# One helper for the accumulator and PSUM bank of each adaLN modulation sum

A Trainium2 kernel in raw Bass, reviewed for correctness before it was run.

## The reference

~~~python
import math
import jax, jax.numpy as jnp
from jax import lax
import numpy as np
D_MODEL = 1024
BATCH = 1
SEQ = 1024
DEPTH = 1
GLA_HEADS = 4
GLA_DK = 64
GLA_DV = 128
GLA_RANK = 16
GLA_TAU = 16.0
GLA_CHUNK = 16
DIFF_HEADS = 4
DIFF_DH = 64
DIFF_DV = 2 * DIFF_DH
Q_BLOCK = 128
ALIBI_MAX_BIAS = 8.0
D_FF = 2816
EPS = 1e-6
N_BRANCH = 2
N_MOD = 9
GLA_KW = GLA_HEADS * GLA_DK
GLA_VW = GLA_HEADS * GLA_DV
DIFF_QW = DIFF_HEADS * 2 * DIFF_DH
DIFF_VW = DIFF_HEADS * DIFF_DV
IN_SIZES = (GLA_KW, GLA_KW, GLA_VW, GLA_VW, GLA_RANK, DIFF_QW, DIFF_QW, DIFF_VW, N_BRANCH * D_MODEL)
IN_COLS = GLA_KW * 2 + GLA_VW * 2 + GLA_RANK + DIFF_QW * 2 + DIFF_VW + N_BRANCH * D_MODEL
kernel_name = "hybrid_gla_diffattn_macaron_adaln"
def split_points(sizes):
    pts, acc = [], 0
    for s in sizes[:-1]:
        acc += s
        pts.append(acc)
    return pts
def rmsnorm(x, g):
    xf = x.astype(jnp.float32)
    y = xf * lax.rsqrt(jnp.mean(xf * xf, axis=-1, keepdims=True) + EPS)
    return (y * g.astype(jnp.float32)).astype(x.dtype)
def modulate(xn, shift, scale):
    return xn * (1.0 + scale[:, None, :]) + shift[:, None, :]
def swiglu(x, w_in, w_out):
    g, u = jnp.split(x @ w_in, 2, axis=-1)
    return (jax.nn.silu(g) * u) @ w_out
def gla(q, k, v, a_low, w2, b2):
    B, S, _ = q.shape
    C = GLA_CHUNK
    N = S // C
    f32 = jnp.float32
    log_a = jax.nn.log_sigmoid((a_low @ w2 + b2).astype(f32)) / GLA_TAU
    def chunks(t, d):
        return t.reshape(B, N, C, GLA_HEADS, d).transpose(0, 3, 1, 2, 4).astype(f32)
    qc = chunks(q, GLA_DK) * (GLA_DK ** -0.5)
    kc = chunks(k, GLA_DK)
    vc = chunks(v, GLA_DV)
    b = jnp.cumsum(chunks(log_a, GLA_DK), axis=3)
    b_last = b[:, :, :, -1:, :]
    causal = jnp.tril(jnp.ones((C, C), dtype=bool))
    diff = b[:, :, :, :, None, :] - b[:, :, :, None, :, :]
    decay = jnp.exp(jnp.where(causal[:, :, None], diff, -jnp.inf))
    scores = jnp.einsum('bhntk,bhnsk,bhntsk->bhnts', qc, kc, decay)
    o_intra = jnp.einsum('bhnts,bhnsv->bhntv', scores, vc)
    kv = jnp.einsum('bhnck,bhncv->nbhkv', kc * jnp.exp(b_last - b), vc)
    chunk_decay = jnp.exp(b_last[:, :, :, 0, :]).transpose(2, 0, 1, 3)
    def step(state, inp):
        dec, kvn = inp
        return dec[..., None] * state + kvn, state
    s0 = jnp.zeros((B, GLA_HEADS, GLA_DK, GLA_DV), f32)
    _, s_prev = lax.scan(step, s0, (chunk_decay, kv))
    o_inter = jnp.einsum('bhnck,nbhkv->bhncv', qc * jnp.exp(b), s_prev)
    o = o_intra + o_inter
    return o.transpose(0, 2, 3, 1, 4).reshape(B, S, GLA_HEADS, GLA_DV).astype(v.dtype)
def diff_attention(q, k, v, lq1, lk1, lq2, lk2, lam_init):
    B, S, _ = q.shape
    H = DIFF_HEADS
    f32 = jnp.float32
    q = q.reshape(B, S, H, 2, DIFF_DH).transpose(0, 2, 3, 1, 4) * (DIFF_DH ** -0.5)
    k = k.reshape(B, S, H, 2, DIFF_DH).transpose(0, 2, 3, 1, 4)
    v = v.reshape(B, S, H, DIFF_DV).transpose(0, 2, 1, 3)
    lam = (jnp.exp(jnp.sum(lq1.astype(f32) * lk1.astype(f32)))
           - jnp.exp(jnp.sum(lq2.astype(f32) * lk2.astype(f32))) + lam_init)
    slopes = jnp.exp2(-ALIBI_MAX_BIAS * jnp.arange(1, H + 1, dtype=f32) / H)
    NB = S // Q_BLOCK
    qb = q.reshape(B, H, 2, NB, Q_BLOCK, DIFF_DH).transpose(3, 0, 1, 2, 4, 5)
    kpos = jnp.arange(S)
    def block(args):
        qi, i = args
        qpos = i * Q_BLOCK + jnp.arange(Q_BLOCK)
        rel = (qpos[:, None] - kpos[None, :]).astype(f32)
        s = jnp.einsum('bhiqd,bhikd->bhiqk', qi, k).astype(f32)
        s = s - slopes[None, :, None, None, None] * rel
        s = jnp.where(rel >= 0, s, -jnp.inf)
        p = jax.nn.softmax(s, axis=-1)
        a = p[:, :, 0] - lam * p[:, :, 1]
        return jnp.einsum('bhqk,bhkv->bhqv', a.astype(v.dtype), v)
    o = lax.map(block, (qb, jnp.arange(NB)))
    return o.transpose(1, 0, 3, 2, 4).reshape(B, S, H, DIFF_DV)
def token_mixer(u, w_in, gla_alpha_w2, gla_alpha_b, gla_head_norm,
                diff_lq1, diff_lk1, diff_lq2, diff_lk2, diff_head_norm,
                w_branch_a, w_branch_b, w_out, lam_init):
    B, S, _ = u.shape
    proj = u @ w_in
    gq, gk, gv, gr, ga, dq, dk, dv, gates = jnp.split(proj, split_points(IN_SIZES), axis=-1)
    ya = gla(gq, gk, gv, ga, gla_alpha_w2, gla_alpha_b)
    ya = rmsnorm(ya, gla_head_norm) * jax.nn.silu(gr).reshape(B, S, GLA_HEADS, GLA_DV)
    ya = ya.reshape(B, S, GLA_VW) @ w_branch_a
    yb = diff_attention(dq, dk, dv, diff_lq1, diff_lk1, diff_lq2, diff_lk2, lam_init)
    yb = rmsnorm(yb, diff_head_norm) * (1.0 - lam_init)
    yb = yb.reshape(B, S, DIFF_VW) @ w_branch_b
    g_a, g_b = jnp.split(jax.nn.sigmoid(gates), N_BRANCH, axis=-1)
    return (g_a * ya + g_b * yb) @ w_out
def setup_inputs(seed: int = 0) -> dict:
    key = jax.random.key(seed)
    ks = jax.random.split(key, 24)
    L, D = DEPTH, D_MODEL
    nrm = jax.random.normal
    def gain(k, n):
        return 1.0 + 0.02 * nrm(k, (L, n), jnp.float32)
    return {
        "x": nrm(ks[0], (BATCH, SEQ, D), jnp.float32),
        "c": nrm(ks[1], (BATCH, D), jnp.float32),
        "w_ada": nrm(ks[2], (L, D, N_MOD * D), jnp.float32) * (0.5 * D ** -0.5),
        "b_ada": 0.02 * nrm(ks[3], (L, N_MOD * D), jnp.float32),
        "ffn1_norm": gain(ks[4], D),
        "ffn1_w_in": nrm(ks[5], (L, D, 2 * D_FF), jnp.float32) * D ** -0.5,
        "ffn1_w_out": nrm(ks[6], (L, D_FF, D), jnp.float32) * D_FF ** -0.5,
        "mix_norm": gain(ks[7], D),
        "w_in": nrm(ks[8], (L, D, IN_COLS), jnp.float32) * D ** -0.5,
        "gla_alpha_w2": nrm(ks[9], (L, GLA_RANK, GLA_KW), jnp.float32) * GLA_RANK ** -0.5,
        "gla_alpha_b": 0.1 * nrm(ks[10], (L, GLA_KW), jnp.float32),
        "gla_head_norm": gain(ks[11], GLA_DV),
        "diff_lq1": 0.1 * nrm(ks[12], (L, DIFF_DH), jnp.float32),
        "diff_lk1": 0.1 * nrm(ks[13], (L, DIFF_DH), jnp.float32),
        "diff_lq2": 0.1 * nrm(ks[14], (L, DIFF_DH), jnp.float32),
        "diff_lk2": 0.1 * nrm(ks[15], (L, DIFF_DH), jnp.float32),
        "diff_head_norm": gain(ks[16], DIFF_DV),
        "w_branch_a": nrm(ks[17], (L, GLA_VW, D), jnp.float32) * GLA_VW ** -0.5,
        "w_branch_b": nrm(ks[18], (L, DIFF_VW, D), jnp.float32) * DIFF_VW ** -0.5,
        "w_out": nrm(ks[19], (L, D, D), jnp.float32) * D ** -0.5,
        "ffn2_norm": gain(ks[20], D),
        "ffn2_w_in": nrm(ks[21], (L, D, 2 * D_FF), jnp.float32) * D ** -0.5,
        "ffn2_w_out": nrm(ks[22], (L, D_FF, D), jnp.float32) * D_FF ** -0.5,
        "final_norm": 1.0 + 0.02 * nrm(ks[23], (D,), jnp.float32),
    }
def reference(x, c, w_ada, b_ada, ffn1_norm, ffn1_w_in, ffn1_w_out, mix_norm, w_in,
              gla_alpha_w2, gla_alpha_b, gla_head_norm, diff_lq1, diff_lk1, diff_lq2,
              diff_lk2, diff_head_norm, w_branch_a, w_branch_b, w_out, ffn2_norm,
              ffn2_w_in, ffn2_w_out, final_norm):
    h = x
    c_act = jax.nn.silu(c)
    for l in range(DEPTH):
        lam_init = 0.8 - 0.6 * math.exp(-0.3 * l)
        mod = c_act @ w_ada[l] + b_ada[l]
        (sh1, sc1, gt1, sh2, sc2, gt2, sh3, sc3, gt3) = jnp.split(mod, N_MOD, axis=-1)
        u = modulate(rmsnorm(h, ffn1_norm[l]), sh1, sc1)
        h = h + 0.5 * gt1[:, None, :] * swiglu(u, ffn1_w_in[l], ffn1_w_out[l])
        u = modulate(rmsnorm(h, mix_norm[l]), sh2, sc2)
        m = token_mixer(u, w_in[l], gla_alpha_w2[l], gla_alpha_b[l], gla_head_norm[l],
                        diff_lq1[l], diff_lk1[l], diff_lq2[l], diff_lk2[l], diff_head_norm[l],
                        w_branch_a[l], w_branch_b[l], w_out[l], lam_init)
        h = h + gt2[:, None, :] * m
        u = modulate(rmsnorm(h, ffn2_norm[l]), sh3, sc3)
        h = h + 0.5 * gt3[:, None, :] * swiglu(u, ffn2_w_in[l], ffn2_w_out[l])
    return rmsnorm(h, final_norm)
_drawn_inputs = setup_inputs
def setup_inputs(seed=0):
    import zlib
    import numpy as np
    out = dict(_drawn_inputs(seed))
    spreads = {}
    factors = {'b_ada': 2.951,
     'ffn1_norm': 8.0,
     'mix_norm': 8.0,
     'gla_alpha_b': 8.0,
     'gla_head_norm': 23.342,
     'diff_lq1': 7.387,
     'diff_lk1': 3.125,
     'diff_lq2': 64.0,
     'diff_lk2': 6.233,
     'diff_head_norm': 64.0,
     'ffn2_norm': 30.442,
     'final_norm': 8.42}
    for name, (base, spread) in spreads.items():
        noise = np.random.default_rng([zlib.crc32(name.encode()), seed]).standard_normal(out[name].shape)
        drawn = base * np.exp(spread * noise) if base else spread * noise
        out[name] = __import__('jax').numpy.asarray(drawn.astype(out[name].dtype))
    for name, factor in factors.items():
        out[name] = (out[name] * factor).astype(out[name].dtype)
    return out
~~~

## The kernel before

This version passed the check below.

Parts that the change does not touch are left out, as marked.

~~~python
import numpy as np
import concourse.bass as bass
from concourse import mybir
from contextlib import ExitStack
F32 = mybir.dt.float32
F32R = mybir.dt.float32r
I32 = mybir.dt.int32
ALU = mybir.AluOpType
ACT = mybir.ActivationFunctionType
AX = mybir.AxisListType
P = 128
D = 1024
S = 1024
KT = D // P
TT = S // P
HALF = S // 2
D_FF = 2816
FT = D_FF // P
GROUPS = FT // 2
DOWN = 2 * KT
EPS = 1e-6
N_MOD = 9
ADA_FIRST = 3
SLOTS = 3
ADA_SLOTS = 4
FFN_UNITS = 3 * FT
GLA_H, GLA_DK, GLA_DV, GLA_RANK, GLA_TAU = 4, 64, 128, 16, 16.0
DIFF_H, DIFF_DH, DIFF_DV, ALIBI = 4, 64, 128, 8.0
LAM_INIT = 0.2
KW, VW = GLA_H * GLA_DK, GLA_H * GLA_DV
QW, DVW = DIFF_H * 2 * DIFF_DH, DIFF_H * DIFF_DV
C_GQ, C_GK, C_GV, C_GR = 0, KW, 2 * KW, 2 * KW + VW
C_GA = C_GR + VW
C_DQ = C_GA + GLA_RANK
C_DK, C_DV = C_DQ + QW, C_DQ + 2 * QW
C_GATE = C_DV + DVW
CT = KW // P
LEVELS = 7
EC = (LEVELS + 2) * P
U_GA, U_GQ, U_GK, U_GV = 0, 1, 3, 5
U_HEAD, U_BRANCH = 9, 25
U_OUT = U_BRANCH + 24
MIX_UNITS = U_OUT + KT
EARLY = 3
# ... lines 45 to 48 left out
BRANCH_UNIT = {what: U_BRANCH + n for n, what in enumerate(_order)}
MB = FFN_UNITS
BASE = [0, FFN_UNITS + MIX_UNITS]
ROWS = {}
# ... lines 53 to 57 left out
N_ROWS = _n
def build_program(nc, a, out):
    ctx = ExitStack()
    with ctx:
        def sb(name, shape, dt=F32):
            return ctx.enter_context(nc.sbuf_tensor(name, shape, dt))
        def sem(name):
            return ctx.enter_context(nc.semaphore(name))
# ... lines 66 to 86 left out
        ada_raw = far[:, 2 * S:6 * S].rearrange("p (j s) -> p j s", j=ADA_SLOTS)
        ada_acc = far[:, 6 * S:7 * S]
        ada_acc1 = far[:, 0:S]
        x_tile = [far[:, j * S:(j + 1) * S] for j in (0, 7, 8)]
        sq_b = [[w_raw[:, SLOTS - 1, j * HALF:(j + 1) * HALF] for j in (0, 1)]] + \
# ... lines 92 to 141 left out
        h_dram = nc.dram_tensor("h_dram", (P, KT * S), F32).ap()
        o_tile = [far[:, j * S:(j + 1) * S] for j in range(9) if j != 1]
        ps = [ctx.enter_context(nc.psum_tensor(f"ps{i}", [P, HALF], F32)) for i in range(8)]
        def fm(name):
            return vecT[:, ROWS[name][0]:ROWS[name][1]]
        vec_in = sem("vec_in")
        const_ready = sem("const_ready")
# ... lines 149 to 267 left out
        W_IN = [a["ffn1_w_in"][0], a["ffn2_w_in"][0]]
        W_OUT = [a["ffn1_w_out"][0], a["ffn2_w_out"][0]]
# ... lines 270 to 291 left out
        FILL = [("r", 0), ("r", 1), ("q", 0), ("k", 0), ("v", 0), ("v", 1), ("q", 1), ("k", 1)]
        FILL_UNIT = {"r": 0, "q": 1, "k": 2, "v": 3}
        def fill_of(hd, i):
            if hd == DIFF_H - 1 and i >= 2:
                return "gate", i % 2
            return FILL[i]
        def r_unit(hd):
            return U_HEAD + 3 + 4 * hd
        def completes(hd, i):
            return i in ((1, 6, 7) if hd < DIFF_H - 1 else (1, 3, 5, 7))
        def fill_count(hd, i):
            return 5 * hd + sum(not completes(hd, j) for j in range(i + 1))
        def unit_count(hd, i):
            if hd < DIFF_H - 1:
                return MB + r_unit(hd) + {1: 1, 6: 2, 7: 4}[i]
            return MB + r_unit(hd) + (i + 1) // 2
        FIRST = [("k", 0), ("k", 1), ("q", 0), ("q", 1)]
        def first_ready(engine, n):
            if n % 2 == 0:
                engine.wait_ge(first_done, n // 2 + 1)
            else:
                engine.wait_ge(unit_done, MB + U_HEAD + n // 2 + 1)
        def q_scale(hd):
            return 4.0 ** hd
        X_BANK = (0, 1, 4, 5)
        by_half = [(hf, k) for hf in range(2) for k in range(KT)]
        LATE = KT - SLOTS
        SQUARES = [by_half, by_half, [(hf, k) for k in range(LATE) for hf in range(2)] +
                   [(hf, k) for hf in range(2) for k in range(LATE, KT)], by_half]
        FIRST_RSTD = [12, 12, 14, 12]
        def sq_count(n, hf, k):
            return n * 2 * KT + SQUARES[n].index((hf, k)) + 1
        def add_count(n, hf, k):
            return n * 2 * (KT - 1) + [t for t in SQUARES[n] if t[1] > 0].index((hf, k)) + 1
        def half_added(n, hf):
            return add_count(n, hf, KT - 1)
        def piece(n, hf, k):
            return (2 * n + hf) * KT + k
        def out_res(m, hf):
            return 2 * m + hf + 1 if m < LATE else 2 * LATE + hf * SLOTS + m - LATE + 1
        def width(i, cc):
            return min(HALF, (i + 1) * P - cc * HALF)
        def half(hf):
            return slice(hf * HALF, (hf + 1) * HALF)
        def tile(t):
            return slice(t * P, (t + 1) * P)
        def first_halves(x, l):
            return x.rearrange("p (j two r) -> p j two r", two=2, r=P >> (l + 1))[:, :, 0, :]
        def second_halves(x, l):
            return x.rearrange("p (j two r) -> p j two r", two=2, r=P >> (l + 1))[:, :, 1, :]
        def blocks(x, l):
            return x.rearrange("p (j r) -> p j r", r=P >> (l + 1))
        POOL_LEVELS = 6
        def k_products(eng, t, c, levels):
            for l in levels:
                e = first_halves(ed[c][:, l * P:(l + 1) * P], l)
                mult = eng.tensor_tensor(e, e, first_halves(gk[c][:, tile(t)], l), ALU.mult)
            return mult
        def unit0(f, g):
            return BASE[f] + 4 + 6 * (g - 1)
        def gate_unit(f, j, jj):
            if isinstance(j, int) and j < 2:
                return BASE[f] + 2 * j
            return unit0(f, 0) + 3 * (j - jj) + 4 * jj
        @block.sync
        def _(sp):
            def columns(n, slot, w, c):
                if not (isinstance(n, int) and n < SLOTS):
                    sp.wait_ge(w_split, n - SLOTS + 1)
                elif n == SLOTS - 1:
                    sp.wait_ge(sq_used, half_added(0, 1))
                sp.dma_start(w_raw[:, slot, :].rearrange("p (k m) -> p k m", k=KT),
                             w[:, c].rearrange("(k p) m -> p k m", p=P)).then_inc(w_in_sem[slot], 16)
            def rows(n, slot, w, r):
                sp.wait_ge(w_split, n - SLOTS + 1)
                sp.dma_start(w_raw[:, slot, :], w[r, :]).then_inc(w_in_sem[slot], 16)
            def ada(m, k):
                i = m * KT + k
                if not (isinstance(i, int) and i < ADA_SLOTS):
                    sp.wait_ge(ada_used, i - ADA_SLOTS + 1)
                sp.dma_start(ada_raw[:, k % ADA_SLOTS, :],
                             a["w_ada"][0][k * P:(k + 1) * P, bass.ds(m * D, D)]).then_inc(ada_in[k % ADA_SLOTS], 16)
            def pair(f, n, slot, j):
                if not (isinstance(n, int) and n == 0):
                    columns(n, slot % SLOTS, W_IN[f], bass.ds(j * P, P))
                columns(n + 1, (slot + 1) % SLOTS, W_IN[f], bass.ds(D_FF + j * P, P))
            def outs(f, n, slot, g):
                rows(n, slot % SLOTS, W_OUT[f], bass.ds(g * 2 * P, P))
                rows(n + 1, (slot + 1) % SLOTS, W_OUT[f], bass.ds(g * 2 * P + P, P))
            def ffn(f):
                pair(f, BASE[f], 0, 0)
                pair(f, BASE[f] + 2, 2, 1)
                if f == 0:
                    for k in range(KT):
                        ada(2, k)
                def body(g, with_ada):
                    n = unit0(f, g)
                    pair(f, n, 1, 2 * g)
                    if with_ada:
                        for k in range(KT):
                            ada(g + ADA_FIRST - 1, k)
                    outs(f, n + 2, 0, g - 1)
                    pair(f, n + 4, 2, 2 * g + 1)
                first = 1
                if f == 0:
                    first = 1 + N_MOD - ADA_FIRST
                    with sp.Fori(1, first) as g:
                        body(g, True)
                with sp.Fori(first, GROUPS) as g:
                    body(g, False)
                outs(f, unit0(f, GROUPS), 1, GROUPS - 1)
# ... lines 403 to 423 left out
            W = a["w_in"][0]
# ... lines 425 to 459 left out
        def _(pool):
            nc.gpsimd.memset(ident[:], 0.0).then_inc(const_ready, 1)
            nc.gpsimd.memset(ones[:], 1.0).then_inc(const_ready, 1)
            nc.gpsimd.memset(eps_c[:], EPS).then_inc(const_ready, 1)
            pool.wait_ge(const_ready, 3)
# ... lines 465 to 472 left out
            for l in range(LEVELS):
                hb, nb = P >> (l + 1), 1 << l
                e = cum[:, l * P:(l + 1) * P]
                one = blocks(ones[:, 0:P // 2], l)
                select(second_halves(e, l), one, [[2 * hb, nb], [1, hb]], hb, -1, ALU.is_ge)
                select(first_halves(e, l), one, [[-2 * hb, nb], [-1, hb]], 0, 1, ALU.is_gt)
                m = blocks(mask[:, l * P // 2:(l + 1) * P // 2], l)
                select(m, m, [[-2 * hb, nb], [0, hb]], 0, 1, ALU.is_ge)
            select(cum[:, LEVELS * P:(LEVELS + 1) * P], ones[:], [[1, P]], 0, -1, ALU.is_ge)
            select(cum[:, (LEVELS + 1) * P:EC], ones[:], [[-1, P]], 0, 1, ALU.is_gt)
            select(heads2[:, 0:1], heads2[:, 0:1], [[0, 1]], P // 2 - 1, -1, ALU.is_ge)
            select(heads2[:, 1:2], heads2[:, 1:2], [[0, 1]], -P // 2, 1, ALU.is_ge)
# ... lines 485 to 494 left out
            def split_unit(n, slot, loads):
                pool.wait_ge(w_in_sem[slot], 16 * loads)
                if not (isinstance(n, int) and n < SLOTS):
                    pool.wait_ge(unit_done, n - SLOTS + 1)
                pool.sem_inc(w_go, 1)
# ... lines 500 to 504 left out
            def straight(n0, count):
                for n in range(n0, n0 + count):
                    split_unit(n, n % SLOTS, n // SLOTS + 1)
            def adds(n, first=0, last=2 * KT):
                for hf, k in SQUARES[n][first:last]:
                    if k == 0:
                        continue
# ... lines 512 to 565 left out
            nc.gpsimd.iota(bias_b, [[-1, S]], base=S - P, channel_multiplier=1,
                           allow_small_or_imprecise_dtypes=True).then_inc(bias_ready, 1)
            pool.wait_ge(bias_ready, 1)
            nc.gpsimd.tensor_scalar(bias_b, bias_b, -DIFF_DH ** 0.5 * 2.0 ** (-ALIBI / DIFF_H), 0.0, ALU.mult,
# ... lines 570 to 578 left out
        def _(act):
            def h_final(n, hf, k):
# ... lines 581 to 584 left out
                else:
                    act.wait_ge(acc_done, DOWN * ((n // 2 + 1) * GROUPS - 1) + hf * KT + k + 1)
            def squares(n, first, last):
                for hf, k in SQUARES[n][first:last]:
                    h_final(n, hf, k)
                    out_ = rstd[hf]
# ... lines 591 to 596 left out
            def root(n, hf):
# ... lines 598 to 601 left out
                nc.scalar.activation(rstd[hf], rstd[hf], ACT.Exp, scale=-0.5).then_inc(rstd_ready, 1)
            def first_root(n, first=0):
                squares(n, first, FIRST_RSTD[n])
                root(n, 0)
                if n != 2:
                    squares(n, FIRST_RSTD[n], 2 * KT)
            def norm(n):
                for hf, k in by_half:
# ... lines 610 to 616 left out
                    j = piece(n, hf, k)
                    sh = mod[:, 3 * n * KT + k:3 * n * KT + k + 1]
                    act.wait_ge(un_ready, j + 1)
                    nc.scalar.activation(u_hi[:, k, half(hf)], un_b[j % 4], ACT.Identity, bias=sh).then_inc(uhi_ready, 1)
# ... lines 621 to 623 left out
            def hidden(f, j, jj):
# ... lines 625 to 631 left out
                for hf in range(2):
                    act.wait_ge(prod_ready, 2 * t + hf + 1)
                    if hf == 0 and not (isinstance(j, int) and j < 2):
                        act.wait_ge(unit_done, unit0(f, 0) + 3 * (j - jj) + 4)
                    nc.scalar.activation(hid_hi[:, jj, hf * HALF:(hf + 1) * HALF],
# ... lines 637 to 645 left out
            def mixer():
# ... lines 647 to 656 left out
                for b in range(4):
                    act.wait_ge(ez_ready, b + 1)
                    nc.scalar.activation(la_b[b], la_b[b], ACT.Ln, bias=ones[:, 0:1]).then_inc(lz_ready, 1)
                for b in range(4):
                    act.wait_ge(la_ready, b + 1)
# ... lines 662 to 853 left out
                            nc.scalar.activation(sig_b[hf], ps[2 + 4 * (m % 2) + hf][:],
                                                 ACT.Sigmoid).then_inc(sig_ready, 1)
                high_z((6, 7))
            act.wait_ge(lam_ps, 1)
            nc.scalar.activation(lams[:, 2:4], ps[6][:, 0:2], ACT.Exp).then_inc(lam_e, 1)
            act.wait_ge(vecT_ready, 1)
            nc.scalar.activation(c_act[:], fm("c"), ACT.Silu).then_inc(c_ready, 1)
            nc.scalar.preload_act_table_set("natural_log_exp_and_others")
            for i in range(2 * TT):
                t, k0 = i // 2, 4 * (i % 2)
                act.wait_ge(x_t, i + 1)
                nc.scalar.activation(h[:, k0:k0 + 4, t * P:(t + 1) * P],
                                     ps[X_BANK[i % 4]][:].rearrange("p (k s) -> p k s", k=4), ACT.Copy).then_inc(h_act, 1)
                if i % 2 and t >= 4:
                    squares(0, 2 * (t - 4), 2 * (t - 3))
            first_root(0, KT)
            root(0, 1)
            norm(0)
            ffn(0)
            nc.scalar.preload_act_table_set("natural_log_exp_and_others")
            first_root(1)
            norm(1)
            mixer()
            nc.scalar.preload_act_table_set("natural_log_exp_and_others")
            first_root(2)
            norm(2)
            ffn(1)
            nc.scalar.preload_act_table_set("natural_log_exp_and_others")
            first_root(3)
            root(3, 1)
            for i in range(2 * TT):
                hf, kg, t = i // 8, i // 4 % 2, 4 * (i // 8) + i % 4
                act.wait_ge(y_t, i + 1)
                nc.scalar.activation(o_tile[t][:, half(kg)], ps[i % 4 + 4][:], ACT.Copy).then_inc(o_ready, 1)
        @block.vector
        def _(dve):
            def chunk(m):
                for k in range(KT):
                    i = m * KT + k
                    dve.wait_ge(ada_in[k % ADA_SLOTS], 16 * (m * (KT // ADA_SLOTS) + k // ADA_SLOTS + 1))
                    if not (isinstance(i, int) and i == 0):
                        dve.wait_ge(ada_used, i)
                    acc = ada_acc1 if isinstance(m, int) and m == 1 else ada_acc
                    if k == 0:
                        if not (isinstance(m, int) and m < 2):
                            dve.wait_ge(ada_sum, m)
                        nc.vector.tensor_scalar(acc, ada_raw[:, 0, :], c_act[:, 0:1], None,
                                                ALU.mult).then_inc(ada_used, 1)
                    else:
                        nc.vector.scalar_tensor_tensor(acc, ada_raw[:, k % ADA_SLOTS, :], c_act[:, k:k + 1],
                                                       acc, ALU.mult, ALU.add).then_inc(ada_used, 1)
            def chunk_out(m):
                dve.wait_ge(ada_sum, m + 1)
                nc.vector.tensor_tensor(mod[:, bass.ds(m * KT, KT)], ps[6 if isinstance(m, int) and m == 1 else 7][:, 0:KT], vecT[:, bass.ds(m * KT, KT)],
                                        ALU.add).then_inc(mod_ready, 1)
            def scale(n, g):
                m = 3 * n + 1
                dve.wait_ge(mod_ready, m + 1)
                nc.vector.scalar_tensor_tensor(scale_c[:, n, :], mod[:, m * KT:(m + 1) * KT], 1.0, fm(g),
                                               ALU.add, ALU.mult).then_inc(scale_ready, 1)
            def out_residual(m, hf):
                if m >= LATE and hf == 0:
                    dve.wait_ge(out_half, m - LATE + 1)
                else:
                    dve.wait_ge(unit_done, MB + U_OUT + m + 1)
                nc.vector.scalar_tensor_tensor(h[:, m, half(hf)], ps[2 * ((m + 1) % 4) + hf][:],
                                               mod[:, 5 * KT + m:5 * KT + m + 1], h[:, m, half(hf)],
                                               ALU.mult, ALU.add).then_inc(res_ready, 1)
            def norm(n):
                dve.wait_ge(scale_ready, n + 1)
                for i in range(2 * KT + 1):
                    if n == 2 and i in (4, 8):
                        out_residual(KT - 2 if i == 4 else KT - 1, 1)
                    if i < 2 * KT:
                        hf, k = by_half[i]
                        j = piece(n, hf, k)
                        if k == 0:
                            dve.wait_ge(rstd_ready, 2 * n + hf + 1)
                        if j >= 4:
                            dve.wait_ge(ulo_pool if k % 2 else ulo_dve, j // 2 - 1)
                        nc.vector.scalar_tensor_tensor(un_b[j % 4], h[:, k, half(hf)], scale_c[:, n, k:k + 1], rstd[hf],
                                                       ALU.mult, ALU.mult).then_inc(un_ready, 1)
                    if i >= 1:
                        hf, k = by_half[i - 1]
                        if k % 2 == 0:
                            j = piece(n, hf, k)
                            dve.wait_ge(uhi_ready, j + 1)
                            nc.vector.scalar_tensor_tensor(u_lo[:, k, half(hf)], un_b[j % 4],
                                                           mod[:, 3 * n * KT + k:3 * n * KT + k + 1],
                                                           u_hi[:, k, half(hf)].bitcast(F32), ALU.add,
                                                           ALU.subtract).then_inc(ulo_dve, 1)
            def hidden(f, j, jj):
                t = f * FT + j
                dve.wait_ge(unit_done, gate_unit(f, j, jj) + 2)
                for hf in range(2):
                    s = slice(hf * HALF, (hf + 1) * HALF)
                    dve.wait_ge(silu_ready, 2 * t + hf + 1)
                    if hf == 0 and not (isinstance(t, int) and t == 0):
                        dve.wait_ge(hlo_ready, 2 * t)
                    nc.vector.tensor_tensor(prod_b[:, s], silu_b[:, s], ps[4 * jj + 2 + hf][:],
# ... lines 954 to 969 left out
            def ffn(f):
                if f == 0:
                    chunk(2)
                    chunk_out(2)
                    dve.wait_ge(mod_ready, 3)
                    nc.vector.tensor_scalar(gate_c[:, 0, :], mod[:, 2 * KT:3 * KT], 0.5, None, ALU.mult)
                hidden(f, 0, 0)
                def body(g, with_ada):
# ... lines 978 to 983 left out
                    hidden(f, 2 * g, 0)
                first = 1
                if f == 0:
                    first = 1 + N_MOD - ADA_FIRST
                    with dve.Fori(1, first) as g:
                        body(g, True)
                with dve.Fori(first, GROUPS) as g:
                    body(g, False)
                if f == 0:
                    scale(1, "mix_norm")
                    scale(2, "ffn2_norm")
                    nc.vector.tensor_scalar(gate_c[:, 1, :], mod[:, 8 * KT:9 * KT], 0.5, None, ALU.mult)
                hidden(f, FT - 1, 1)
                residual(f, GROUPS - 1, last=True)
            def low_part(out_, x, hi, done):
                nc.vector.tensor_tensor(out_, x, hi.bitcast(F32), ALU.subtract).then_inc(done, 1)
# ... lines 1000 to 1262 left out
            dve.wait_ge(vec_t, 1)
            nc.vector.tensor_copy(vecT[:, 0:N_ROWS], ps[7][:, 0:N_ROWS]).then_inc(vecT_ready, 1)
            dve.wait_ge(vecT_ready, 1)
            nc.vector.tensor_copy(gains[:, 0:1], fm("gla_head_norm")).then_inc(gains_ready, 1)
# ... lines 1267 to 1273 left out
            chunk_out(0)
            chunk_out(1)
            scale(0, "ffn1_norm")
            norm(0)
            ffn(0)
            norm(1)
            mixer()
            norm(2)
            ffn(1)
            for hf in range(2):
                dve.wait_ge(rstd_ready, 6 + hf + 1)
                for k in range(KT):
                    s = slice(hf * HALF, (hf + 1) * HALF)
                    g0 = ROWS["final_norm"][0] + k
                    nc.vector.scalar_tensor_tensor(h[:, k, s], h[:, k, s], vecT[:, g0:g0 + 1], rstd[hf],
                                                   ALU.mult, ALU.mult).then_inc(y_ready, 1)
        @block.tensor
        def _(pe):
            def three(out_, w, x, start, stop):
                for q, (i, j) in enumerate(((0, 0), (0, 1), (1, 0))):
                    mm = nc.tensor.matmul(out_, w[i], x[j], start=(start and q == 0), stop=(stop and q == 2))
                return mm
            def mean_square(n, hf):
                pe.wait_ge(sq_used, half_added(n, hf))
                nc.tensor.matmul(ps[2 + hf][:], ones[:], rstd[hf], start=True, stop=True).then_inc(ms_done, 1)
            def first_units(norm, n):
                for hf in range(2):
                    for i in range(2):
                        pe.wait_ge(w_split, n + i + 1)
                        slot = (n + i) % SLOTS
                        for k in range(KT):
                            if i == 0:
                                j = piece(norm, hf, k)
                                pe.wait_ge(ulo_pool if k % 2 else ulo_dve, j // 2 + 1)
                            mm = three(ps[2 * i + hf][:], (w_hi[:, slot, tile(k)], w_lo[:, slot, tile(k)]),
                                       (u_hi[:, k, half(hf)], u_lo[:, k, half(hf)]), k == 0, k == KT - 1)
                            if (hf, i, k) == (0, 0, 3 * (norm - 1)):
                                mean_square(norm, 1)
                        if hf == 1:
                            mm.then_inc(unit_done, 1)
            def column_sums(m):
                pe.wait_ge(ada_used, (m + 1) * KT)
                first = isinstance(m, int) and m == 1
                for j in range(KT):
                    mm = nc.tensor.matmul(ps[6 if first else 7][:, j:j + 1], (ada_acc1 if first else ada_acc)[:, tile(j)], ones[:, 0:1],
                                          start=True, stop=True)
                mm.then_inc(ada_sum, 1)
            def project(n, slot, bank, first=None, made=None, midway=None):
                pe.wait_ge(w_split, n + 1)
                for k in range(KT):
                    if first is not None:
                        pe.wait_ge(made, first + 2 * k + 2)
                    if midway is not None and k == KT // 2:
                        midway()
                    c = slice(k * P, (k + 1) * P)
                    for w, u in ((w_hi, u_hi), (w_hi, u_lo), (w_lo, u_hi)):
                        for hf in range(2):
                            mm = nc.tensor.matmul(ps[bank + hf][:], w[:, slot, c], u[:, k, hf * HALF:(hf + 1) * HALF],
                                                  start=(k == 0 and u is u_hi and w is w_hi),
                                                  stop=(k == KT - 1 and w is w_lo))
                return mm
            def hidden_in(f, j, jj, n, slot, first=None):
                mm = project(n, slot % SLOTS, 4 * jj, first)
                mm.then_inc(unit_done, 1)
                if f == 0 and isinstance(j, int) and j == 1:
                    pe.wait_ge(mod_ready, 3)
                mm = project(n + 1, (slot + 1) % SLOTS, 4 * jj + 2)
                mm.then_inc(unit_done, 1)
            def down(f, g, n, slot, norm=None):
                pe.wait_ge(w_split, n + 2)
                if norm is None:
                    pe.wait_ge(hlo_ready, 2 * (f * FT + 2 * g + 2))
                def part(i, j):
                    hf, m = i // KT, i % KT
                    for q, (w, x) in enumerate(((w_hi, hid_hi), (w_hi, hid_lo), (w_lo, hid_hi))):
                        mm = nc.tensor.matmul(ps[4 + i % 4][:], w[:, (slot + j) % SLOTS, tile(m)], x[:, j, half(hf)],
                                              start=(j == 0 and q == 0), stop=(j == 1 and q == 2))
                    return mm
                if norm is not None:
                    pe.wait_ge(prod_ready, 2 * (f * FT + 2 * g + 2))
                    pe.wait_ge(hlo_ready, 2 * (f * FT + 2 * g + 1))
                    for i in range(4):
                        part(i, 0)
                    pe.wait_ge(hlo_ready, 2 * (f * FT + 2 * g + 2))
                for i in range(2 * KT):
                    if norm is not None and i == 12:
                        mean_square(norm, 0)
                    if i >= 4:
# ... lines 1362 to 1367 left out
            def ffn(f):
# ... lines 1369 to 1374 left out
                def body(g, with_ada):
# ... lines 1376 to 1388 left out
                    mm.then_inc(unit_done, 1)
                first = 1
                if f == 0:
                    first = 1 + N_MOD - ADA_FIRST
                    with pe.Fori(1, first) as g:
                        body(g, True)
                with pe.Fori(first, GROUPS) as g:
                    body(g, False)
                down(f, GROUPS - 1, unit0(f, GROUPS), 1, 2 * f + 1)
            def mixer():
                first_units(1, MB)
                free = [None, (low_ready, 2), (gqk_act, 2), (gqk_act, 4), (gqk_dve, 2), (gqk_dve, 4)]
                def unit(u):
# ... lines 1402 to 1406 left out
                    project(MB + u, u % SLOTS, 2 * (u % 2)).then_inc(unit_done, 1)
                def turn_v(src, bank, gate):
                    for t in range(TT):
                        mm = nc.tensor.transpose(ps[bank + t // 4][:, tile(t % 4)], src[:, tile(t)], ident[:])
                        if gate and t % 4 == 3:
                            mm.then_inc(v_tr, 1)
# ... lines 1413 to 1416 left out
                for t in range(TT):
                    mm = nc.tensor.matmul(ps[4 + t // 2][:, (t % 2) * KW:(t % 2 + 1) * KW], low[:, tile(t)], w2b[:],
                                          start=True, stop=True)
                    if t % 2:
                        mm.then_inc(z_done, 1)
# ... lines 1422 to 1438 left out
                def decays(t, c):
                    for p in range(3):
# ... lines 1441 to 1443 left out
                        for q, la in enumerate((la_hi, la_lo)):
                            mm = nc.tensor.matmul(ps[4 + n % 2][:, 0:hi - lo], la[:, t, tile(c)], cum[:, lo:hi],
                                                  start=(q == 0), stop=(q == 1))
                        mm.then_inc(piece_ready, 1)
                def scores(t, c):
# ... lines 1449 to 1451 left out
                    if t + c > 0:
                        pe.wait_ge(pred_ready, CT * t + c)
                    nc.tensor.matmul(ps[6][:, 448:450], qk[c], heads2[:], start=True, stop=True)
                    for l in range(LEVELS):
                        for hh in range(2):
                            ch = slice(hh * GLA_DK, (hh + 1) * GLA_DK)
                            e = ed[c][ch, l * P:(l + 1) * P]
                            mm = nc.tensor.matmul(blocks(ps[6 + hh][:, l * P // 2:(l + 1) * P // 2], l), e,
                                                  second_halves(e, l), start=True, stop=True)
                    mm.then_inc(score_done, 1)
                    if t > 0:
# ... lines 1463 to 1465 left out
                        for hh in range(2):
                            ch = slice(hh * GLA_DK, (hh + 1) * GLA_DK)
                            nc.tensor.matmul(ps[2 + hh][:, tile(c)], state[ch, c, :], ed[c][ch, LEVELS * P:(LEVELS + 1) * P],
                                             start=(c == 0), stop=False, skip_group_check=True)
                    if t < TT - 1:
                        n = piece_at["T", t, c]
                        free_piece(n)
                        nc.tensor.transpose(ps[4 + n % 2][:, 0:P], ed[c][:, (LEVELS + 1) * P:EC],
                                            ident[:]).then_inc(piece_ready, 1)
                def first_part(t, j):
# ... lines 1476 to 1487 left out
                def sum_squares(t):
                    n = piece_at["ms", t]
                    free_piece(n)
                    pe.wait_ge(ogsq_ready, t + 1)
                    nc.tensor.matmul(ps[4 + n % 2][:], ones[:], og_sq, start=True, stop=True).then_inc(piece_ready, 1)
                pe.wait_ge(lalo_ready, 4)
                pe.wait_ge(const_ready, 6 + 6 * LEVELS + 4)
                for c in range(CT):
                    decays(0, c)
                for t in range(TT):
# ... lines 1498 to 1502 left out
                    if t < TT - 1:
                        pe.wait_ge(piece_used, piece_at["T", t, 1] + 1)
                        for c in range(CT):
                            for hh in range(2):
                                ch = slice(hh * GLA_DK, (hh + 1) * GLA_DK)
                                mm = nc.tensor.matmul(ps[0][ch, tile(c)], kd[:, c * P + hh * GLA_DK:c * P + (hh + 1) * GLA_DK],
                                                      gv[:, t, tile(2 * c + hh)], start=True, stop=True)
                        mm.then_inc(kv_done, 1)
                    if t > 0:
                        sum_squares(t - 1)
                    pe.wait_ge(pred_ready, CT * (t + 1))
                    for c in range(CT):
                        for hh in range(2):
                            mm = nc.tensor.matmul(ps[2 + hh][:, tile(c)], gv[:, t, tile(2 * c + hh)], st[:, tile(2 * c + hh)],
                                                  start=(t == 0), stop=True, skip_group_check=True)
                    mm.then_inc(o_done, 1)
                def key_scores(hd, i):
                    for cc in range(i // 4 + 1):
# ... lines 1521 to 1524 left out
                        for q, (x, y) in enumerate(((dq_hi, dk_hi), (dq_hi, dk_lo), (dq_lo, dk_hi))):
                            for m in range(2):
                                ch = slice(m * DIFF_DH, (m + 1) * DIFF_DH)
                                mm = nc.tensor.matmul(ps[4 + 2 * (n % 2) + m][:, 0:wide], x[ch, tile(i)],
                                                      y[ch, cc * HALF:cc * HALF + wide], start=(q == 0), stop=(q == 2))
                        mm.then_inc(s_done, 1)
# ... lines 1531 to 1537 left out
                def turn_a(hd, i):
                    pe.wait_ge(a_ready, TT * hd + i + 1)
                    for cc in range(i // 4 + 1):
                        n = ring_at["T", hd, i, cc]
                        free_ring(n)
                        for j in range(width(i, cc) // P):
                            mm = nc.tensor.transpose(ps[1 + n % 2][:, tile(j)], sc_b[i % 2][0][:, tile(4 * cc + j)], ident[:])
                        mm.then_inc(at_done, 1)
                def values(hd, i):
# ... lines 1547 to 1550 left out
                    for cc in range(i // 4 + 1):
                        n = chunk_at["T", hd, i, cc]
                        pe.wait_ge(atlo_ready, n + 1)
                        for j in range(width(i, cc) // P):
                            kb = 4 * cc + j
                            for q, at in enumerate((at_hi, at_lo)):
                                mm = nc.tensor.matmul(ps[3][:, 0:2 * P], at[n % 2][:, tile(j)],
                                                      dv[:, kb].rearrange("p two d -> p (two d)"),
                                                      start=(kb == 0 and q == 0), stop=(kb == i and q == 1))
                        mm.then_inc(pv_done, 1)
                def turn_out(hd, hf):
# ... lines 1562 to 1564 left out
                    for t in range(4):
                        mm = nc.tensor.transpose(ps[1 + n % 2][:, tile(t)], on[:, tile(t)], ident[:])
                    mm.then_inc(on_t, 1)
                def turn_v_half(hd, hf):
# ... lines 1569 to 1574 left out
                    for t in range(4):
                        mm = nc.tensor.transpose(ps[0][:, tile(t)], v_t[1][:, tile(4 * hf + t)], ident[:])
                    mm.then_inc(v_tr, 1)
                def fill(hd, i):
# ... lines 1579 to 1695 left out
            pe.wait_ge(lam_s, 2)
            nc.tensor.matmul(ps[6][:, 0:2], ones[0:1, :], lams[0:1, 0:2], start=True, stop=True).then_inc(lam_ps, 1)
            pe.wait_ge(vec_in, 16 * len(ROWS))
            nc.tensor.transpose(ps[7][:, 0:N_ROWS], vec[0:N_ROWS, :], ident[0:N_ROWS, 0:N_ROWS]).then_inc(vec_t, 1)
            for i in range(2 * TT):
                t, k0 = i // 2, 4 * (i % 2)
# ... lines 1702 to 1726 left out
NAMES = ["x", "c", "w_ada", "b_ada", "ffn1_norm", "ffn1_w_in", "ffn1_w_out", "mix_norm", "w_in",
# ... lines 1728 to 1730 left out
def kernel(**inputs):
# ... lines 1732 to 1735 left out
    for name in NAMES:
        arr = np.ascontiguousarray(inputs[name])
        arrays[f"in_{name}"] = arr
        args[name] = nc.dram_tensor(f"in_{name}", arr.shape, mybir.dt.from_np(arr.dtype), kind="ExternalInput").ap()
    out = nc.dram_tensor("out_h", (1, S, D), F32, kind="ExternalOutput").ap()
# ... lines 1741 to 1744 left out
~~~

## The change

The modulation vector is built in nine chunks: VectorE accumulates the weighted `w_ada` rows, TensorE sums over the partitions with a ones column, and VectorE adds the bias. Chunk 1 has its own accumulator and PSUM bank so that it can overlap chunk 0. The choice was written out separately in `chunk`, `chunk_out` and `column_sums`. The change puts it into one function, `sum_place(m)`, which returns the accumulator and the bank, so that the three places cannot drift apart.

~~~diff
--- before.py
+++ after.py
@@ -346,8 +346,12 @@
             for l in levels:
                 e = first_halves(ed[c][:, l * P:(l + 1) * P], l)
                 mult = eng.tensor_tensor(e, e, first_halves(gk[c][:, tile(t)], l), ALU.mult)
             return mult
+        def sum_place(m):
+            if isinstance(m, int) and m == 1:
+                return ada_acc1, ps[6]
+            return ada_acc, ps[7]
         def unit0(f, g):
             return BASE[f] + 4 + 6 * (g - 1)
         def gate_unit(f, j, jj):
             if isinstance(j, int) and j < 2:
@@ -892,9 +896,9 @@
                     i = m * KT + k
                     dve.wait_ge(ada_in[k % ADA_SLOTS], 16 * (m * (KT // ADA_SLOTS) + k // ADA_SLOTS + 1))
                     if not (isinstance(i, int) and i == 0):
                         dve.wait_ge(ada_used, i)
-                    acc = ada_acc1 if isinstance(m, int) and m == 1 else ada_acc
+                    acc = sum_place(m)[0]
                     if k == 0:
                         if not (isinstance(m, int) and m < 2):
                             dve.wait_ge(ada_sum, m)
                         nc.vector.tensor_scalar(acc, ada_raw[:, 0, :], c_act[:, 0:1], None,
@@ -903,9 +907,9 @@
                         nc.vector.scalar_tensor_tensor(acc, ada_raw[:, k % ADA_SLOTS, :], c_act[:, k:k + 1],
                                                        acc, ALU.mult, ALU.add).then_inc(ada_used, 1)
             def chunk_out(m):
                 dve.wait_ge(ada_sum, m + 1)
-                nc.vector.tensor_tensor(mod[:, bass.ds(m * KT, KT)], ps[6 if isinstance(m, int) and m == 1 else 7][:, 0:KT], vecT[:, bass.ds(m * KT, KT)],
+                nc.vector.tensor_tensor(mod[:, bass.ds(m * KT, KT)], sum_place(m)[1][:, 0:KT], vecT[:, bass.ds(m * KT, KT)],
                                         ALU.add).then_inc(mod_ready, 1)
             def scale(n, g):
                 m = 3 * n + 1
                 dve.wait_ge(mod_ready, m + 1)
@@ -1312,12 +1316,11 @@
                         if hf == 1:
                             mm.then_inc(unit_done, 1)
             def column_sums(m):
                 pe.wait_ge(ada_used, (m + 1) * KT)
-                first = isinstance(m, int) and m == 1
+                acc, bank = sum_place(m)
                 for j in range(KT):
-                    mm = nc.tensor.matmul(ps[6 if first else 7][:, j:j + 1], (ada_acc1 if first else ada_acc)[:, tile(j)], ones[:, 0:1],
-                                          start=True, stop=True)
+                    mm = nc.tensor.matmul(bank[:, j:j + 1], acc[:, tile(j)], ones[:, 0:1], start=True, stop=True)
                 mm.then_inc(ada_sum, 1)
             def project(n, slot, bank, first=None, made=None, midway=None):
                 pe.wait_ge(w_split, n + 1)
                 for k in range(KT):
~~~

## The check

The check is the build for the chip, then a run in the instruction-level simulator with its race detector on. The run must end, and the outputs must be finite and agree with the reference within bounds. The ways it can end:

A. it passes
B. a data race: two accesses to the same memory (SBUF, PSUM or DRAM) that nothing orders, a PSUM bank conflict among them
C. a semaphore race: a wait that different increments can meet, or an increment or clear that is not ordered with a wait and can change what the wait sees
D. deadlock or hang: instructions wait on each other for ever, whether the build finds the cycle, the simulator stops, or the run times out
E. NaN or inf turns up in an output or on the way
F. wrong values: finite, but they differ from the reference by more than the check allows
G. a read of memory that was never written or still holds another tile's data, or an access out of bounds
H. the build refuses the kernel: no space, an operand or instruction that the hardware rules do not allow, or a check of the builder such as low-precision accumulation
I. the chip stops the program with an error

## The review, before the run

The question is whether `sum_place` gives each caller the operands it had before, for every kind of `m`, and whether the emitted instructions and waits are otherwise the same.

**Selection, the place that deserves the least trust.** `m` is a Python int outside the loops and a loop-variable expression inside them. The old test was `isinstance(m, int) and m == 1` in all three places, and the helper uses the same test.
- For `m = 0` and `m = 2` it returns `ada_acc, ps[7]`.
- For `m = 1` it returns `ada_acc1, ps[6]`.
- In the loop, `first = 1 + N_MOD - ADA_FIRST` is 7. So `g` runs 1 to 6 and the chunk is `g + 2`, which is 3 to 8.
- That value is not an int, so `isinstance` stops before the comparison and the result is `ada_acc, ps[7]`. No loop trip should have been chunk 1.

**Order of the tuple.** `chunk` takes `[0]`, the accumulator. `chunk_out` takes `[1]`, the bank, and slices `[:, 0:KT]`. `column_sums` unpacks `acc, bank` and uses `bank[:, j:j + 1]` as output and `acc[:, tile(j)]` as the stationary operand. None is swapped. The ones column and `start=True, stop=True` are kept.

**Scope.** The helper stands beside `unit0` in `build_program`, ahead of the engine bodies. `ada_acc`, `ada_acc1` and `ps` are assigned before it. The removed local `first` in `column_sums` had no other use there; `project` has its own parameter of that name. The new locals `acc` and `bank` hide nothing that `column_sums` needs, and `tile` is still the slice function.

**Accumulator reuse.** VectorE writes `ada_acc` and TensorE reads it.
- TensorE waits `ada_used >= (m + 1) * KT`, with eight increments per chunk: 8, 16, 24, up to 72.
- Chunk 2 overwrites `ada_acc` only after `dve.wait_ge(ada_sum, m)`, which is 2, so the sums of chunks 0 and 1 are done. Chunks 3 to 8 wait for 3 to 8.
- Chunk 1 skips that wait, which is safe because it writes `far[:, 0:S]` while chunk 0's sum reads `far[:, 6*S:7*S]`. The helper keeps them apart.
- Inside a chunk, `dve.wait_ge(ada_used, i)` orders each multiply-add after the previous write.

**PSUM.** Chunk 0 is in bank 7 and chunk 1 in bank 6, so TensorE may write chunk 1's columns while VectorE reads chunk 0's. `chunk_out` waits `ada_sum >= m + 1`, and the increment sits on the last of the eight matmuls. Both banks have other users: `lam_ps` and the vector transpose in the prologue, then the FFN outputs. Bank choice, issue position and waits are as in the version that passed, so those orders carry over. Each column is one complete start/stop group, so nothing relies on old accumulation bits.

**Overlap in `far`.** `ada_acc1` shares `far[:, 0:S]` with `x_tile[0]`. The code that orders them is left out of the listing, but the change neither moves the buffer nor alters an access to it.

**DMA slots.** `ada_in[k % ADA_SLOTS]` and the threshold `16 * (m * 2 + k // 4 + 1)` are untouched. `sp.wait_ge(ada_used, i - ADA_SLOTS + 1)` still matches one increment per VectorE instruction.

**Shapes, dtypes, numerics.** The PSUM slice is `[128, 8]` and `mod` and `vecT` are indexed as before, all fp32. The arithmetic and its order do not change. No instruction, wait or increment is added or removed, so no deadlock or semaphore race can be new.

All three call sites resolve to the same operands, so the program should be the same one that passed.

Chances: A 97%, B 0.7%, C 0.3%, D 0.4%, E 0.2%, F 0.5%, G 0.3%, H 0.5%, I 0.1%.

Forecast: A

## The result

The version passed the check.

## Which parts matter

Each of these was run through the same check:

- the change without its part at lines 896 to 896 (from `acc = ada_acc1 if isinstance(m, int) and m == 1 else ada_acc`) of the kernel before: passed the check
- the change without its part at lines 1316 to 1319 (from `first = isinstance(m, int) and m == 1`) of the kernel before: passed the check

## Why

The change moves one choice into a function, and the choice is the same at every call site. `sum_place(m)` tests `isinstance(m, int) and m == 1`. That is the condition `chunk` and `chunk_out` had inline, and the one `column_sums` kept in `first`.

**Which chunk goes where.** Chunks 0 and 2 return `ada_acc, ps[7]`, and chunk 1 returns `ada_acc1, ps[6]`. In the loop, `first` is 1 + 9 - 3 = 7, so `g` runs from 1 to 6. The loads `ada(g + ADA_FIRST - 1, k)` then serve chunks 3 to 8. The loop variable is not a Python int, so these get the shared pair, as before.

**The accumulator.** `column_sums(0)` reads `ada_acc` after `ada_used` reaches 8. The first write of chunk 1 waits for the same 8 and skips `dve.wait_ge(ada_sum, m)`, because that wait stands under `not (isinstance(m, int) and m < 2)`. Nothing in the printed lines orders that read and that write, so the separate `ada_acc1` is what keeps them apart. Had the helper returned `ada_acc` for chunk 1, the two could have raced (not run). Chunk 2 returns to `ada_acc` after `ada_sum` reaches 2.

**The bank.** `chunk_out(0)` and `chunk_out(1)` are adjacent on VectorE. `chunk_out(1)` needs `ada_sum` at 2, and so all 16 increments of `ada_used`, so chunk 1's accumulation must come before both. By the printed waits TensorE may therefore write chunk 1's columns before VectorE has read those of chunk 0. With bank 7 for both, the columns `0:KT` could be overwritten while still needed (not run). Bank 6 avoids this.

**Later use of bank 7.** For `j == 1` of the first FFN, `pe.wait_ge(mod_ready, 3)` stands before the projection into `4 * jj + 2`. With `jj` = 1 that is banks 6 and 7, so the sums of chunks 0, 1 and 2 have been read by then.

**The tuple.** `chunk` takes `[0]`, `chunk_out` takes `[1]`, and `column_sums` unpacks `acc, bank` in that order. A swap would have offered the bank as accumulator in `chunk`, the accumulator in place of the bank as input in `chunk_out`, or the accumulator as matmul output in `column_sums` (not run).

The runs agree. The whole change passed. It also passed with the old inline expression back in `chunk`, and with the old `first` form back in `column_sums`. So at those two places the old text and the helper can stand side by side and still meet on the same accumulator and bank.

The evidence leaves some things open. No run left out the part in `chunk_out` alone. The emitted programs were not compared, so their identity is read from the code. The calls of `chunk` for chunks 0 and 1, every call of `column_sums`, and the loop calls on VectorE are in omitted lines. So is whatever orders `x_tile[0]` against `ada_acc1`, which share `far[:, 0:S]`. Both versions passed with those lines, and the change does not touch them.

## On a chip

No chip run is shown. The Trainium skill's page on PSUM says that two engines on one bank and quadrant at the same time raise an error even at different addresses, so on a chip the separation of banks 6 and 7 and the waits around them matter as they did before the change. By the code the change alters none of them.

## The review in hindsight

The forecast was right. The step that decided it was checking the helper for each kind of `m`: "That value is not an int, so `isinstance` stops before the comparison and the result is `ada_acc, ps[7]`." Together with the check of the tuple order at each caller, this shows that every site keeps its operands. The two runs with a part put back fit that reading.

One passage was thinner than it could be. On the banks the review says "so those orders carry over" and leans on the earlier pass. The printed lines allow more: `chunk_out(0)` and `chunk_out(1)` are adjacent, which makes the second bank necessary unless an omitted line adds a wait, and `pe.wait_ge(mod_ready, 3)` holds the FFN's first write of bank 7 until the sums of chunks 0 to 2 have been read. The conclusion does not change.

## What to carry to other kernels

When a repeated choice of buffer or bank is moved into a helper, evaluate it for every kind of argument, Python ints and loop variables alike, and check which element of the result each caller takes. Then find the waits that are skipped for the special case, here `m < 2`: they show which buffer must stay separate for the order to hold. Before leaning on the earlier version's pass, check that every operand, wait and increment, and the order of the instructions, come out the same, and run the check again.
